# A change to a kernel

A Trainium2 kernel in Tile. Each change is traced through the code before it is run; then its result is given, and at the end why.

## The inputs

From the reference program:

~~~python
D_MODEL = 1024
BATCH = 1
SEQ = 256
DEPTH = 2
GRID_W = 64
CTX_LEN = 256
WIN_H = 8
WIN_W = 16
HD_A = 64
H_A = D_MODEL // 2 // HD_A
H_B = 4
DV_B = D_MODEL // 2 // H_B
DK_B = DV_B // 2
MLSTM_CHUNK = 64
HD_C = 128
H_C = D_MODEL // HD_C
KV_C = max(H_C // 4, 1)
Q_BLOCK = 128
ROPE_THETA = 10000.0
N_EXPERTS = 16
N_GROUPS = 4
EXP_PER_GROUP = N_EXPERTS // N_GROUPS
TOP_K = 2
D_FF_EXPERT = D_MODEL // 2
N_EVEN = (DEPTH + 1) // 2
N_ODD = DEPTH // 2
D_MIX = H_A * HD_A + H_B * DV_B
SIZES_EVEN = (H_A * HD_A, H_A * HD_A, H_A * HD_A,
              H_B * DK_B, H_B * DK_B, H_B * DV_B, H_B * DV_B, 4 * H_B)
D_IN_EVEN = sum(SIZES_EVEN)
SIZES_ODD = (H_C * HD_C, KV_C * HD_C, KV_C * HD_C)
D_IN_ODD = sum(SIZES_ODD)
EPS = 1e-6
NEG_BIG = -1e30
N_HEADS = 8
HEAD_DIM = 128
N_KV_HEADS = 2
ROPE_FRACTION_DIV = 4
ROPE_THETA_2 = 500000.0
IDX_HEADS = 8
IDX_DIM = 64
TOPK_MAX = 256
CONF_WIDTH = D_MODEL
CONF_KERNEL = 31
SC_WIDTH = D_MODEL
SC_KERNEL = 3
FFN_DIM = 2816
def setup_inputs(seed=0):
    out = dict(first_inputs(seed))
    for name, value in second_inputs(seed + 1).items():
        if name != "x":
            out[name + "_2"] = value
    return out
def setup_inputs(seed=0):
    import zlib
    import numpy as np
    out = dict(_drawn_inputs(seed))
    spreads = {}
    factors = {'na_q_norm_g': 8.0,
     'na_k_norm_g': 7.615,
     'na_rpb': 8.0,
     'gqa_q_norm_g': 5.25,
     'gqa_k_norm_g': 5.199,
     'q_norm_g_2': 5.98,
     'k_norm_g_2': 5.862,
     'conf_conv_b_2': 4.98,
     'conf_ln_b_2': 8.0,
     'ffn_conv_b_2': 4.958}
    for name, (base, spread) in spreads.items():
        noise = np.random.default_rng([zlib.crc32(name.encode()), seed]).standard_normal(out[name].shape)
        drawn = base * np.exp(spread * noise) if base else spread * noise
        out[name] = __import__('jax').numpy.asarray(drawn.astype(out[name].dtype))
    for name, factor in factors.items():
        out[name] = (out[name] * factor).astype(out[name].dtype)
    return out
~~~

## The kernel

This version passes the check below. Parts that the changes do not touch are left out, as marked.

~~~python
from contextlib import ExitStack
import numpy as np
import concourse.bass as bass
import concourse.tile as tile
from concourse import mybir
F32 = mybir.dt.float32
F32R = mybir.dt.float32r
BF = mybir.dt.bfloat16
I32 = mybir.dt.int32
AF = mybir.ActivationFunctionType
ALU = mybir.AluOpType
AX = mybir.AxisListType
PSUM = bass.MemoryType.PSUM
P = 128
D = 1024
KD = D // P
# ... lines 17 to 19 left out
class Core:
    def __init__(self, tc, ctx, ins):
        self.tc, self.nc, self.ins = tc, tc.nc, ins
        nc = self.nc
        pool = lambda name, bufs, **kw: ctx.enter_context(tc.tile_pool(name=name, bufs=bufs, **kw))
        self.held = []
        self.splits = []
        self.between = None
# ... lines 28 to 39 left out
        self.ident = c.tile([P, P], F32, name="ident")
# ... lines 41 to 46 left out
        for L in range(2):
# ... lines 48 to 52 left out
    def acc(self, name="acc"):
        return self.acc_p.tile([P, 512], F32, name=name, tag="acc")
    def ps(self, name="ps"):
        return self.ps_p.tile([P, 512], F32, name=name, tag="ps")
    def raw(self, more=None):
        self.turn = (self.turn + 1) % (self.RAW + (self.MORE if more else 0))
        if self.turn < self.RAW:
            return self.raw_p.tile([P, 2, 512], F32, name="raw", tag="raw")
        return more.tile([P, 2, 512], F32, name="rawm", tag="rawm", bufs=self.MORE)
    def load(self, src, n):
        raw = self.raw()
        self.nc.sync.dma_start(raw[:, :, :n], src.rearrange("(k p) n -> p k n", p=P))
        return raw
    def split_w(self, raw, n=512):
        nc = self.nc
        h = self.wh_p.tile([P, 2, 512], F32R, name="wh", tag="wh")
# ... lines 69 to 87 left out
    def lin_tok(self, x, w, n, tiles, outs, raws=None):
# ... lines 89 to 94 left out
    def lin_feat(self, x, w, n, T, out, t0=0, raws=None):
        nk = w.shape[0] // P
        for k0, h, l in self.chunks(w, n, raws):
            for j in range(n // P):
                o, first = out(j)
# ... lines 100 to 120 left out
    def split(self, h, l, src, scale=None):
        nc = self.nc
        if scale is None:
            nc.scalar.copy(h, src)
            nc.vector.tensor_tensor(l, src, h, op=ALU.subtract)
        else:
            nc.scalar.activation(h, src, AF.Copy, scale=scale)
            return nc.vector.scalar_tensor_tensor(l, src, scale, h, op0=ALU.mult, op1=ALU.subtract)
    def transpose(self, out, in_):
        n = in_.partition_size() if hasattr(in_, "partition_size") else in_.shape[0]
        self.nc.tensor.transpose(out, in_, self.ident[:n, :n])
    def rsqrt_small(self, out, ms, n):
        self.nc.gpsimd.tensor_tensor(out, ms, self.mhalf[:, :n], op=ALU.pow)
class Stats:
# ... lines 135 to 140 left out
    def gather(self, x, i=0, place=None):
# ... lines 142 to 144 left out
        last = nc.scalar.activation(sq.rearrange("p (n w) -> p n w", w=256), x, AF.Square)
# ... lines 146 to 151 left out
    def settle(self):
# ... lines 153 to 155 left out
        for i, sq in self.sq.items():
            half = sq[:, :256]
            if sq.shape[1] > 256:
                last = nc.vector.tensor_tensor(half, half, sq[:, 256:], op=ALU.add)
# ... lines 160 to 200 left out
NF = FF // P
# ... lines 202 to 204 left out
    at, n = {}, 0
    for name, w in (("n1", 8), ("cw", 8 * TAPS), ("cb", 8), ("lg", 8), ("lb", 8), ("sw", 24), ("n2", 8), ("qk", 2),
                    ("fw", 3 * 2 * NF), ("fb", 2 * NF)):
        at[name] = (n, w)
# ... lines 209 to 219 left out
def block2_layer(c, L, x, xs, w, st, out=None):
    nc, tc = c.nc, c.tc
    T = 256
    at, ncol = cols2()
# ... lines 224 to 240 left out
                t = s.tile([P, T], F32, name="nt", tag="nt", bufs=3)
# ... lines 242 to 247 left out
        c.between = lambda: next(steps, None)
    def finish(steps):
        c.between = None
        for _ in steps:
            pass
    with ExitStack() as ctx:
# ... lines 254 to 267 left out
        def conv_in(j):
            first = j == 0
# ... lines 270 to 349 left out
        ps = c.ps()
# ... lines 351 to 471 left out
        oh, ol = c.pair2()
# ... lines 473 to 515 left out
                t_ = s.tile([P, T], F32, name="nt", tag="nt", bufs=3)
                nc.vector.scalar_tensor_tensor(t_, conf[:, k, :], g("lg", k), r, op0=ALU.mult, op1=ALU.mult)
# ... lines 518 to 539 left out
    with ExitStack() as ctx:
# ... lines 541 to 543 left out
        fh = s.tile([P, NF, T], F32R, name="fh")
        fl = s.tile([P, NF, T], F32R, name="fl")
        def conv(ps, dst, f0, first):
            u = s.tile([P, 2, T + 2], F32, name="u", tag="u", bufs=2)
            nc.gpsimd.memset(u[:, :, :2], 0.0)
            if first:
# ... lines 550 to 553 left out
            for i in range(2):
                f = f0 + i
                nc.scalar.activation(dst[:, i, :], ps[:, i, :], AF.Identity, bias=g("fb", f), scale=g("fw", 3 * f + 2))
# ... lines 557 to 559 left out
        for j0 in range(0, NF, 4):
# ... lines 561 to 563 left out
            first = j0 == 0
            if first:
                stepwise(steps)
            ba = c.lin_feat2(xs if first else h, w["w_up"][:, c0:c0 + n], n)
            for b in range(n // 256):
                t_ = s.tile([P, 2, T], F32, name="ga", tag="ga", bufs=4)
                conv(ba[b], t_, j0 + 2 * b, first)
                gs.append(t_)
            ba = c.lin_feat2(xs if first else h, w["w_up"][:, FF + c0:FF + c0 + n], n)
            if first:
                finish(steps)
            for b in range(n // 256):
                va = s.tile([P, 2, T], F32, name="va", tag="va", bufs=2)
                conv(ba[b], va, NF + j0 + 2 * b, first)
# ... lines 578 to 581 left out
                c.split(fh[:, k:k + 2, :], fl[:, k:k + 2, :], th)
        if out is not None:
            xt = to_token_major(c, s, x)
            for j in range(2):
                cols = slice(j * 512, j * 512 + 512)
                ba = [c.acc(), c.acc()]
                c.lin_tok((fh, fl), w["w_down"][:, cols], 512, (0, 1), ba)
                for t in range(2):
                    nc.vector.tensor_tensor(xt[t][:, cols], xt[t][:, cols], ba[t], op=ALU.add)
                    nc.sync.dma_start(out[t * P:(t + 1) * P, cols], xt[t][:, cols])
            return None, None
        st, xs = Stats(c), c.pair2()
        for j in range(2):
            ba = c.lin_feat2((fh, fl), w["w_down"][:, j * 512:(j + 1) * 512], 512)
            for b in range(2):
                k = 4 * j + 2 * b
                nc.vector.tensor_tensor(x[:, k:k + 2, :], x[:, k:k + 2, :], ba[b], op=ALU.add)
                scaled(c, xs, x, c.n1[:, L + 1, :], (k, k + 1))
                (st.gather_later if j else st.gather)(x[:, k:k + 2, :])
    return xs, st
def block2_consts(c, pool):
    nc = c.nc
    c.const2 = pool
    part = lambda n: pool.tile([P, KD, 256], F32R, name=n, tag=n)
    c.pair2 = lambda: (part("bh"), part("bl"))
    bh = part("bh")
# ... lines 608 to 611 left out
    return bh, part("bl")
def to_feature_major(c, xt, x, st, i0):
    nc = c.nc
    for t in range(2):
        for j in range(2):
            ps = c.ps()
            for i in range(4):
                c.transpose(ps[:, i * P:(i + 1) * P], xt[:, t, (4 * j + i) * P:(4 * j + i + 1) * P])
# ... lines 620 to 622 left out
def to_token_major(c, pool, x):
    nc = c.nc
    out = []
    for t in range(2):
        xt = pool.tile([P, D], F32, name=f"xt{t}")
        for j in range(2):
# ... lines 629 to 631 left out
            nc.vector.tensor_copy(xt[:, 4 * j * P:(4 * j + 4) * P], ps)
        out.append(xt)
# ... lines 634 to 647 left out
class Mods:
    def __init__(self, c, L):
        self.c, self.L = c, L
        self.m = c.b1.tile([P, 48, 2], F32, name=f"mod{L}")
        self.b = c.b1.tile([P, 48], F32, name=f"adab{L}")
        c.nc.sync.dma_start(self.b, c.ins[f"adab_{L}"])
    def part(self, sc, bank, slots=()):
        c, nc = self.c, self.c.nc
        w = c.ins["ada_w"][self.L]
        o = bank()
        for k in range(KD):
# ... lines 659 to 662 left out
            for g in range(4):
                nc.tensor.matmul(o[32 * g:32 * g + 32, :], c.cs[:, k, :], raw[g // 2][:, g % 2, :], start=k == 0,
                                 stop=k == KD - 1, skip_group_check=True)
            if k < KD - 1:
                yield
        row = c.const.tile([P, 512], F32, name="adarow", tag="sq", bufs=3)
        nc.scalar.copy(row, o)
        pt = c.ps("adat")
        for j in range(4):
            c.transpose(pt[:, j * P:(j + 1) * P], row[:, j * P:(j + 1) * P])
        src = pt.rearrange("p (j g r) -> p g j r", g=4, r=32)[:, :, :, 0:2]
        dst = self.m[:, 16 * sc:16 * sc + 16, :].rearrange("p (g j) r -> p g j r", g=4)
        bias = self.b[:, 16 * sc:16 * sc + 16].rearrange("p (g j) -> p g j", g=4)
        for r in range(2):
            nc.vector.tensor_tensor(dst[:, :, :, r], src[:, :, :, r], bias, op=ALU.add)
# ... lines 678 to 680 left out
    def scale(self, name, i, gain):
        nc = self.c.nc
        a = self.c.b1.tile([P, KD, 2], F32, name=f"{name}{self.L}")
# ... lines 684 to 687 left out
def modulate(c, s, segs, A, mods, shift, put, ring=None):
    for k in range(KD):
        for i, (x, r, rstd) in enumerate(segs):
            if ring is None:
                t = s.tile([P, 256], F32, name="nt", tag="nt", bufs=3)
            else:
                t = ring[:, (k * len(segs) + i) % ring.shape[1], :]
            ins = c.nc.vector.scalar_tensor_tensor(t, x[:, k, :], A[:, k, r:r + 1], rstd, op0=ALU.mult, op1=ALU.mult)
            put(i, k, t, mods.col(shift, k, r))
    return ins.ins
def modulate_split(c, s, segs, A, mods, h):
    nc = c.nc
    def put(i, k, t, b):
        hv, lv = (v[:, k, 256 * i:256 * i + 256] for v in h)
        nc.scalar.activation(hv, t, AF.Identity, bias=b)
        nc.vector.scalar_tensor_tensor(lv, t, b, hv, op0=ALU.add, op1=ALU.subtract)
    modulate(c, s, segs, A, mods, 0, put)
def modulate_normed(c, s, segs, A, mods, h):
    nc = c.nc
    for k, (xn, r, t0) in ((k, seg) for k in range(KD) for seg in segs):
        hv, lv = (v[:, k, t0:t0 + 256] for v in h)
        a, b = A[:, k, r:r + 1], mods.col(0, k, r)
        nc.scalar.activation(hv, xn[:, k, :], AF.Identity, bias=b, scale=a)
        t = s.tile([P, 256], F32, name="nt", tag="nt", bufs=2)
        nc.vector.tensor_scalar(t, xn[:, k, :], a, b, op0=ALU.mult, op1=ALU.add)
        nc.vector.tensor_tensor(lv, t, hv, op=ALU.subtract)
def softmax_rows(c, s, pr, ps, n, scale=None):
# ... lines 715 to 720 left out
    nc.scalar.activation(pr[:, :n], ps[:, :n], AF.Exp, bias=mx, scale=1.0 if scale is None else scale, accum_out=sm)
    nc.vector.reciprocal(sm, sm)
    nc.vector.tensor_scalar(pr[:, :n], pr[:, :n], sm, None, op0=ALU.mult)
def even_mixer(c, s, h, nMr, gq, xl, xc, mods, ada):
    nc, ins = c.nc, c.ins
    W = ins["even_w_in"]
    c.between = lambda: ada(1)
# ... lines 728 to 738 left out
    banks = [c.acc() for _ in range(4)]
# ... lines 740 to 745 left out
    c.split(wgh, wgl, wg)
    o = c.acc()
# ... lines 748 to 750 left out
    nc.scalar.activation(G, o, AF.Identity, bias=cst[:, 2:3])
    ps = c.ps()
# ... lines 753 to 758 left out
    for o, c0 in ((pi, 0), (pf, 64)):
        for p in range(4):
            nc.tensor.matmul(o[0:32, p * P:(p + 1) * P], Gt[:, p, c0:c0 + 32], c.ident, start=True, stop=True,
                             skip_group_check=True)
            nc.tensor.matmul(o[32:64, p * P:(p + 1) * P], Gt[:, order[p], c0 + 32:c0 + 64], rev, start=True,
                             stop=True, skip_group_check=True)
# ... lines 765 to 770 left out
    nc.scalar.activation(e1, e1, AF.Ln, bias=c.ones[:R, 0:1])
# ... lines 772 to 784 left out
    for p in range(4):
        xq = t2((P, 3, R))
        ps = c.ps()
        for i in range(3):
            nc.tensor.transpose(ps[:, i * R:(i + 1) * R], q3[i][:, p * P:(p + 1) * P], c.ident[:R, :R])
# ... lines 790 to 793 left out
    ps = c.ps()
# ... lines 795 to 799 left out
    banks = [c.acc() for _ in range(4)]
# ... lines 801 to 812 left out
    for dst, c0, gain in ((qaT, 0, gqs), (kaT, 512, cst[:, 1:2])):
        banks = [c.acc() for _ in range(4)]
# ... lines 815 to 818 left out
        for t in range(4):
# ... lines 820 to 827 left out
            nc.vector.tensor_tensor(qn, qn, m.unsqueeze(2).to_broadcast((P, 8, 64)), op=ALU.mult)
            qns.append(qn)
        late = dst, qns, gain
    va = s.tile([P, 4, 512], F32, name="va", tag="va")
    banks = [c.acc() for _ in range(4)]
# ... lines 833 to 838 left out
    for hd in range(4):
        ada(2)
        r0 = 64 * (hd % 2)
        if hd % 2 == 0:
            qs, ks = (s.tile([P, 2, 512], F32R, name=n, tag="t4", bufs=3) for n in ("mqs", "mks"))
            for v, j in ((qs, hd // 2), (ks, 2 + hd // 2)):
                c.split(v[:, 0, :], v[:, 1, :], mqk[:, j, :])
        qT, kT = qs[r0:r0 + 64], ks[r0:r0 + 64]
        nb = []
        for d in range(2):
            b = c.ps()
            nc.tensor.matmul(b, c.ident[:8, 4 * d + hd:4 * d + hd + 1].to_broadcast((8, P)), nMr, start=True, stop=True)
            nb.append(b)
        PT = {}
        for jt in range(4):
            i0 = 0 if jt < 2 else 256
            S = c.acc()
            c.mm3(S[:, i0:], [kT[:, a, jt * P:(jt + 1) * P] for a in (0, 1)], [qT[:, a, i0:] for a in (0, 1)], True, True)
            for d in range(2):
# ... lines 858 to 862 left out
                bias = gq[:, jt, 0, 4 * d + hd:4 * d + hd + 1]
                dg = slice(jt * P, (jt + 1) * P)
                nc.vector.tensor_tensor(E[:, dg], nb[d][:, dg], tri[:, d, :], op=ALU.add)
                nc.scalar.activation(E[:, dg], E[:, dg], AF.Exp, bias=bias)
                for a, b in rest:
                    nc.scalar.activation(E[:, a:b], nb[d][:, a:b], AF.Exp, bias=bias)
# ... lines 869 to 873 left out
        for it in range(4):
            num = c.acc()
            for d in range(2):
                js = need[d][it]
                for j in js:
                    p0 = it * P - (0 if j < 2 else 256)
                    nc.tensor.matmul(num[:, 129 * d:129 * d + 129], PT[d, j][:, p0:p0 + P], mv[:, j, hd, :],
# ... lines 881 to 883 left out
            nc.vector.scalar_tensor_tensor(dn, nv[:, :, 128], -1.0, gq[:, it, 2, hd:hd + 5:4], op0=ALU.mult,
# ... lines 885 to 887 left out
            hv = hm[:, it, hd, :]
# ... lines 889 to 891 left out
    banks = [c.acc() for _ in range(4)]
# ... lines 893 to 898 left out
    for t in range(4):
# ... lines 900 to 906 left out
        for hd in range(4):
            nc.vector.scalar_tensor_tensor(y[:, hd, :], hm[:, t, hd, :], m[:, hd:hd + 1], mg_g[:, hd * P:(hd + 1) * P],
# ... lines 909 to 911 left out
        ps = c.ps()
        for j in range(4):
            c.transpose(ps[:, j * P:(j + 1) * P], y[:, j, :])
        c.split(cat[0][:, 4:8, t * P:(t + 1) * P], cat[1][:, 4:8, t * P:(t + 1) * P],
                ps.rearrange("p (j q) -> p j q", q=P), scale=0.5)
    for hp in range(4):
        ada(1)
        qk = s.tile([P, 4, 512], F32R, name="naqk", tag=("mv", "hm")[hp % 2])
        for i, v in enumerate((qaT, kaT)):
            c.split(qk[:, 2 * i, :], qk[:, 2 * i + 1, :], v[:, hp, :])
        for seg in (1, 0):
            nk = 4 if seg else 2
            po = c.ps()
            for i in range(2):
                hd = 2 * hp + i
                r0 = 64 * i
                if seg:
                    bias = t2((P, 2, 256), "nab")
                    nc.sync.dma_start(bias, ins["e_rpb"][hd])
                pT = t4((P, 4, 2, P), "pT")
                for tq in range(2):
                    q0 = 256 * seg + tq * P
                    ps = c.acc()
                    c.mm3(ps[:, :nk * P], [qk[r0:r0 + 64, a, q0:q0 + P] for a in (0, 1)],
                          [qk[r0:r0 + 64, a, :nk * P] for a in (2, 3)], True, True)
                    if seg:
                        nc.vector.tensor_tensor(ps[:, 256:], ps[:, 256:], bias[:, tq, :], op=ALU.add)
# ... lines 939 to 944 left out
                for b in range(nk):
                    nc.tensor.matmul(po[r0:r0 + 64, :256], va[:, b, hd * 64:hd * 64 + 64],
                                     pT[:, b].rearrange("p t q -> p (t q)"), start=b == 0, stop=b == nk - 1,
                                     skip_group_check=True)
            t0 = 256 * seg
            c.split(cat[0][:, hp, t0:t0 + 256], cat[1][:, hp, t0:t0 + 256], po[:, :256])
    c.between = None
    ada(upto=24)
    st = Stats(c)
    for j in range(2):
        banks = [c.acc() for _ in range(4)]
        c.lin_feat(cat, ins["even_w_out"][:, j * 512:(j + 1) * 512], 512, 512, lambda i: (banks[i], True))
        for i in range(4):
            k = 4 * j + i
            for x, r, t0 in ((xc, 1, 0), (xl, 0, 256)):
                nc.vector.scalar_tensor_tensor(x[:, k, :], banks[i][:, t0:t0 + 256], mods.col(2, k, r), x[:, k, :],
# ... lines 961 to 963 left out
NE, FE = 16, 512
LATE = 2
AHEAD = 5
def rest_of_experts(c, s, L, segs, mods, hd, oh, wk, pk, overi, nt):
    nc, tc, ins = c.nc, c.tc, c.ins
    T = nt * P
    w1, w3, w2 = (ins[n][L] for n in ("exp_w1", "exp_w3", "exp_w2"))
    rest_d = c.dram.tile([NE, T], F32, name=f"rest{L}")
    flag = nc.values_load(overi[0:1, 0:1], min_val=0, max_val=1)
    with tc.If(flag > 0):
        rest = s.tile([P, nt, NE], F32, name="rest", tag="beats")
        part = s.tile([P, nt, NE], F32, name="restp", tag="rank")
        w = s.tile([P, 2, nt], F32, name="restw")
        nc.vector.tensor_scalar(w, pk, float(P), None, op0=ALU.is_ge)
        nc.vector.tensor_tensor(w, wk, w, op=ALU.mult)
        for k in range(2):
            nc.vector.tensor_tensor(part if k else rest, oh[:, k], w[:, k].unsqueeze(2).to_broadcast((P, nt, NE)),
                                    op=ALU.mult)
        nc.vector.tensor_tensor(rest, rest, part, op=ALU.add)
        ps = c.ps()
        for t in range(nt):
            c.transpose(ps[:NE, t * P:(t + 1) * P], rest[:, t, :])
        rr = s.tile([NE, T], F32, name="restr", tag="mtf")
        nc.vector.tensor_copy(rr, ps[:NE, :T])
        nc.sync.dma_start(rest_d[:, :], rr)
        with tc.For_i(0, NE, 1) as e:
# ... lines 990 to 998 stand in the diff
                        c.transpose(ps[:, i * P:(i + 1) * P], row[:, (4 * j + i) * P:(4 * j + i + 1) * P])
                    nc.vector.tensor_copy(hT[:, 4 * j:4 * j + 4, :], ps.rearrange("p (i q) -> p i q", q=P))
                a, b = c.acc(), c.acc()
                for o, w in ((a, w1), (b, w3)):
                    for k in range(KD):
# ... lines 1004 to 1017 stand in the diff
                for j in range(2):
                    o = c.acc()
                    for k in range(4):
                        wt = s.tile([P, FE], F32, name="restm", tag="mtf")
# ... lines 1022 to 1028 stand in the diff
                        c.transpose(ps[:, i * P:(i + 1) * P], y[:, i * P:(i + 1) * P])
                    for i in range(4):
                        k = 4 * j + i
                        nc.vector.scalar_tensor_tensor(x[:, k, t0:t0 + P], ps[:, i * P:(i + 1) * P], mods.col(5, k, r),
                                                       x[:, k, t0:t0 + P], op0=ALU.mult, op1=ALU.add)
def zeros(c, L, T, zero):
    nc = c.nc
    yd = c.dram.tile([2 * T, D], F32, name=f"yd{L}")
    nc.gpsimd.memset(zero, 0.0)
    for i in range(2 * T // P):
        nc.sync.dma_start(yd[i * P:(i + 1) * P, :].rearrange("p (a n) -> p a n", a=2),
                          zero.unsqueeze(1).to_broadcast((P, 2, 512)))
    return yd
def moe(c, s, L, segs, mods, A, st, yd, later):
    nc, tc, ins = c.nc, c.tc, c.ins
    T = 256 * len(segs)
    nt = T // P
    w1, w3, w2 = (ins[n][L] for n in ("exp_w1", "exp_w3", "exp_w2"))
    c.MORE = 20 if later else 19
    rw = s.tile([P, KD, 32], F32, name="rw")
    nc.sync.dma_start(rw, ins["m_rw"])
    mc = s.tile([P, 2 * NE + 12 + 2 * P], F32, name="mc")
    nc.sync.dma_start(mc, ins["m_cst"])
    rb = mc[:, 0:NE]
    tokp = mc[:, NE:NE + 12].rearrange("p (a t) -> p a t", a=3)
    slot = mc[:, NE + 12:NE + 12 + P]
    pick = mc[:, NE + 12 + 2 * P:]
    cr = c.ps()
    for k in range(KD):
# ... lines 1058 to 1069 stand in the diff
    rstds = st.rstd(0, len(segs))
    made = []
# ... lines 1072 to 1084 stand in the diff
    nc.vector.tensor_copy(ub, mc[:, NE + 12 + P:NE + 12 + 2 * P])
    ob = s.tile([P, P], BF, name="ob")
    nc.gpsimd.memset(ob, 1.0)
    small = lambda n, *w, dt=F32: s.tile([P, *w, nt, NE], dt, name=n)
    beats = s.tile([P, nt * 4, 16], F32, name="beats")
    nc.gpsimd.memset(beats, 0.0)
    sc, sl = small("sc"), small("sl")
    known = nc.scalar.activation(sc, lg[:, :nt * NE].rearrange("p (t e) -> p t e", e=NE), AF.Tanh, scale=0.5).ins
    hd = c.dram.tile([T, D], F32, name=f"hd{L}")
    xts = []
    for t in range(nt):
# ... lines 1096 to 1106 stand in the diff
    tt = nc.vector.tensor_tensor
    nc.vector.tensor_scalar(sc, sc, 0.5, 0.5, op0=ALU.mult, op1=ALU.add)
    tt(sl, sc, rb.unsqueeze(1).to_broadcast((P, nt, NE)), op=ALU.add)
    pr = sl.rearrange("p t (g a b) -> p (t g) a b", a=2, b=2)
    hi = s.tile([P, nt * 4, 2], F32, name="hi")
    tt(hi, pr[:, :, :, 0], pr[:, :, :, 1], op=ALU.max)
    two = s.tile([P, nt * 4, 2], F32, name="two")
    tt(two, pr[:, :, :, 0], pr[:, :, :, 1], op=ALU.add)
    gs, g2 = (s.tile([P, nt * 4], F32, name=n) for n in ("gs", "g2"))
# ... lines 1116 to 1127 left out
    tt(fg, fg, fh2.rearrange("p t h -> p (t h)").unsqueeze(2).to_broadcast((P, nt * 2, 2)), op=ALU.mult)
# ... lines 1129 to 1131 left out
    for e, f, op in ((2, 0, ALU.is_ge), (0, 2, ALU.is_gt)):
        tt(ab[:, :, e:e + 2, f:f + 2], v[:, :, f:f + 2].unsqueeze(2).to_broadcast(shp),
           v[:, :, e:e + 2].unsqueeze(3).to_broadcast(shp), op=op)
# ... lines 1135 to 1139 left out
    oh = small("oh", 2)
    g16 = lambda a: a.rearrange("p t (g e) -> p (t g) e", g=4)
    fgb = fg.rearrange("p h b -> p (h b)").unsqueeze(2).to_broadcast((P, nt * 4, 4))
    nc.vector.scalar_tensor_tensor(g16(both), rank, 1.5, fgb, op0=ALU.is_lt, op1=ALU.mult)
    for k in range(2):
        nc.vector.scalar_tensor_tensor(g16(oh[:, k]), rank, float(k), fgb, op0=ALU.is_equal, op1=ALU.mult)
    pp = c.ps()
    for t in range(nt + 1):
        for j in range(min(t + 1, nt)):
            nc.tensor.matmul(pp[:, t * NE:(t + 1) * NE], ub if j == t else ob, both[:, j, :], start=j == 0,
                             stop=j == min(t, nt - 1), skip_group_check=True)
    q0 = s.tile([P, nt], F32, name="q0")
    nc.vector.scalar_tensor_tensor(q0, pp[:, 0:nt * NE:NE], 1.0, both[:, :, 0], op0=ALU.add, op1=ALU.mult)
# ... lines 1153 to 1176 stand in the diff
    nc.vector.tensor_tensor(rk[:, :, :, 1, :], oh, tokp[:, 1:3, :nt].unsqueeze(3).to_broadcast(shp), op=ALU.mult)
    tp = small("tp", 2)
    nc.vector.tensor_tensor(tp, oh, pp[:, :nt * NE].rearrange("p (t e) -> p t e", e=NE).unsqueeze(1).to_broadcast(shp),
                            op=ALU.mult)
    pk = s.tile([P, 2, nt], F32, name="pk")
    nc.vector.tensor_reduce(pk, tp, axis=AX.X, op=ALU.add)
    po = c.ps()
    sbs = [s.tile([P, nt, P], F32R, name="slotb", tag=t) for t in ("fh", "fl")]
    sb = []
    for n, (k, t) in enumerate((k, t) for k in range(2) for t in range(nt)):
        b = sbs[k][:, t, :]
        nc.vector.tensor_scalar(b, slot, pk[:, k, t:t + 1], None, op0=ALU.is_equal)
        nc.tensor.matmul(po[:, :2 * NE], b, rk[:, k, t].rearrange("p a e -> p (a e)"), start=n == 0,
                         stop=n == 2 * nt - 1, skip_group_check=True)
        sb.append((b, k, t))
# ... lines 1192 to 1200 left out
    overi = s.tile([1, 1], I32, name="overi")
    nc.vector.tensor_copy(overi, over[0:1, 1:2])
    ws = small("ws", 2)
    nc.vector.tensor_tensor(ws, oh, sc.unsqueeze(1).to_broadcast(shp), op=ALU.mult)
    wk = s.tile([P, 2, nt], F32, name="wk")
    nc.vector.tensor_reduce(wk, ws, axis=AX.X, op=ALU.add)
    den = s.tile([P, nt], F32, name="den")
    nc.vector.tensor_tensor(den, wk[:, 0], wk[:, 1], op=ALU.add)
    nc.vector.reciprocal(den, den)
    nc.vector.tensor_tensor(wk, wk, den.unsqueeze(1).to_broadcast((P, 2, nt)), op=ALU.mult)
    nc.vector.tensor_tensor(ws, oh, wk.unsqueeze(3).to_broadcast(shp), op=ALU.mult)
    wsr = small("wsr", 2, 2, dt=F32R)
    nc.scalar.copy(wsr[:, 0], ws)
    nc.vector.tensor_tensor(wsr[:, 1], ws, wsr[:, 0], op=ALU.subtract)
    fh, fl = (s.tile([P, 4, P], F32R, name=n, tag=n) for n in ("fh", "fl"))
    th = s.tile([P, FE], F32, name="mth")
    def part(w, k):
        raw = c.raw(s)
        v = raw if w.shape[-1] == 512 else raw.rearrange("p a n -> p (a n)").unsqueeze(1)
        c.lastload = nc.sync.dma_start(v, w.rearrange("(p k a) n -> k p a n", k=4, p=P)[k]).ins
        return raw
    parts = lambda w: [lambda k=k: part(w, k) for k in range(4)]
    queue = []
    for e in range(NE + 1):
        if e < NE:
            queue += parts(w1[e]) + parts(w3[e])
        if e > 0:
            queue += parts(w2[e - 1])
    c.turn = c.RAW - 1
    ready = []
    for i in range(c.RAW + c.MORE):
        with tc.issue_after(c.lastload) if i >= c.MORE else ExitStack():
            ready.append(queue.pop(0)())
    def take():
# ... lines 1235 to 1241 stand in the diff
                                     bounds_check=T - 1, oob_is_err=False)
    def tokens(e):
        xg = xgs[e % 3]
        for j in range(2):
            ps = c.ps()
            for i in range(4):
                c.transpose(ps[:, i * P:(i + 1) * P], xg[:, (4 * j + i) * P:(4 * j + i + 1) * P])
            split_tokens(j, ps)
        if e + 2 < NE:
            gather(e + 2)
        return xh, xl
    def up(e, x, last):
        a, b = c.acc(), c.acc()
        c.lin_tok(x, w1[e], 512, (0,), (a,), raws=take)
        if last is not None:
            last = features(last)
# ... lines 1258 to 1260 left out
        f = s.tile([P, FE], F32, name="mtf", tag="mtf")
        q = lambda a: a.rearrange("t (p i) -> t p i", i=4)
        nc.vector.tensor_tensor(f.rearrange("t (i p) -> t p i", i=4), q(th), q(b), op=ALU.mult)
        return f, last
    def features(f):
        ps = c.ps()
        for i in range(4):
            c.transpose(ps[:, i * P:(i + 1) * P], f[:, i * P:(i + 1) * P])
        c.split(fh, fl, ps.rearrange("p (i q) -> p i q", q=P), scale=0.5)
        return fh, fl
    done = [None, None]
    def down(e, fh, fl):
        o = [c.acc(), c.acc()]
        for k in range(4):
            wh, wl = c.split_w(take())
            for j in range(2):
                done[0] = c.mm3(o[j], (fh[:, k, :], fl[:, k, :]), (wh[:, j, :], wl[:, j, :]), k == 0, k == 3)
        w = wsl[:, e:e + 1]
        if e < NE - LATE:
            y = s.tile([P, D], F32, name="ye", tag="xt", bufs=2)
            for j in range(2):
                nc.scalar.activation(y[:, j * 512:(j + 1) * 512], o[j], AF.Copy, scale=w)
            scatter(e, y)
        else:
            yh, yl = (s.tile([P, D], F32R, name=n, tag="rawm", bufs=c.MORE) for n in ("yh", "yl"))
            for j in range(2):
                done[1] = c.split(yh[:, j * 512:(j + 1) * 512], yl[:, j * 512:(j + 1) * 512], o[j], scale=w)
            return yh, yl
# ... lines 1289 to 1296 stand in the diff
        for t in range(nt):
            g = []
            for k in range(2):
                g.append(c.raw().rearrange("p a b -> p (a b)"))
                nc.sync.dma_start(g[k], rows[t, :, k])
            gs.append(g)
    x, f = (xh, xl), None
    ys = []
    for e in range(NE):
        f, last = up(e, x, f)
        if e == 0:
            pw = c.ps()
            for a in range(2):
                for n, (b, k, t) in enumerate(sb):
                    nc.tensor.matmul(pw[:, :NE], b, wsr[:, a, k, t], start=a == n == 0, stop=a == 1 and n == 2 * nt - 1,
                                     skip_group_check=True)
            wsl = s.tile([P, NE], F32, name="wsl")
            nc.vector.tensor_copy(wsl, pw[:, :NE])
        if e + 1 < NE:
            x = tokens(e + 1)
        if e > 0:
            ys.append(down(e - 1, *last))
        if e == NE - LATE:
            rows_back()
            which = s.tile([P, LATE, T], F32R, name="which", tag="rawm", bufs=c.MORE)
            for i in range(LATE):
                for t in range(nt):
                    nc.vector.tensor_scalar(which[:, i, t * P:(t + 1) * P], slot, float(P * t), lastt[:, i:i + 1],
                                            op0=ALU.add, op1=ALU.is_equal)
    f = features(f)
    ys.append(down(NE - 1, *f))
    ys = ys[NE - LATE:]
    for g in gs:
        with tc.issue_after(done[1].ins if g is gs[-1] else c.splits[-1]):
            nc.vector.tensor_tensor(g[0], g[0], g[1], op=ALU.add)
    def first_sum(k, ts):
        for t in ts:
            nc.tensor.matmul(banks[k][:, t * P:(t + 1) * P], gs[t][0][:, k * P:(k + 1) * P], c.ident, start=t == 0,
                             stop=False, skip_group_check=True)
    st = Stats(c)
    banks = []
    with tc.issue_after(done[0].ins):
        banks += [(c.ps if k < 3 else c.acc)() for k in range(AHEAD)]
# ... lines 1340 to 1342 left out
        for k in range(KD):
            if k >= AHEAD:
                banks.append(c.acc())
                first_sum(k, range(nt))
            ps = banks[k]
            for i, yy in enumerate(ys):
                for a, y in enumerate(yy):
                    nc.tensor.matmul(ps[:, :T], y[:, k * P:(k + 1) * P], which[:, i, :], start=False,
                                     stop=i == LATE - 1 and a == 1, skip_group_check=True)
            for i, (x, r) in enumerate(segs):
                nc.vector.scalar_tensor_tensor(x[:, k, :], ps[:, 256 * i:256 * i + 256], mods.col(5, k, r), x[:, k, :],
                                               op0=ALU.mult, op1=ALU.add)
            if k % 2:
                for i, (x, r) in enumerate(segs):
# ... lines 1357 to 1361 left out
    if not later:
        c.held = [(st.settle().ins, q.ins)] * 3
    return st
def odd_mixer(c, s, xl, xc, st, mods, A, ada):
    nc, ins = c.nc, c.ins
# ... lines 1367 to 1378 left out
    h.append(s.tile([P, KD, 512], F32R, name="hl"))
    rstds = st.rstd(0, 2)
    modulate_split(c, s, ((xc, 1, rstds[0]), (xl, 0, rstds[1])), A, mods, h)
# ... lines 1382 to 1385 left out
    for a in range(2):
        bc = lambda v: v.unsqueeze(1).to_broadcast((P, 2, v.shape[-1]))
# ... lines 1388 to 1391 left out
    def heads(pv, n, a, t, dst, m=None):
# ... lines 1393 to 1412 left out
        bc = lambda v: v.unsqueeze(1).to_broadcast((P, n, v.shape[-1]))
# ... lines 1414 to 1418 left out
    c.between = lambda: ada(1)
    banks = [c.acc() for _ in range(4)]
# ... lines 1421 to 1437 left out
    for j in range(2):
        banks = [c.acc() for _ in range(2)]
# ... lines 1440 to 1447 left out
    c.between = None
    for hd in range(8):
        ada(2)
        if hd == 1:
            queries(1)
        g0 = hd // 4
        pT = pTs[hd % 3]
        for tq in range(2):
            ps = c.acc()
            nc.tensor.matmul(ps, qT[:, hd, tq * P:(tq + 1) * P], kT[:, g0, :], start=True, stop=True)
            pr = t2((P, 512))
            softmax_rows(c, s, pr, ps, 512, qm[:, tq, hd:hd + 1])
# ... lines 1460 to 1467 left out
        c.split(cat[0][:, hd, :], cat[1][:, hd, :], po[:, :256])
    ada(upto=40)
    st = Stats(c)
    for j in range(2):
        banks = c.lin_feat2(cat, ins["odd_w_out"][:, j * 512:(j + 1) * 512], 512)
        for i in range(4):
            k = 4 * j + i
            nc.vector.scalar_tensor_tensor(xl[:, k, :], banks[i // 2][:, i % 2, :], mods.col(2, k, 0), xl[:, k, :],
                                           op0=ALU.mult, op1=ALU.add)
            st.add(0, xl[:, k:k + 1, :])
# ... lines 1478 to 1497 left out
def layout2(inp, L):
    v = lambda n: np.asarray(inp[n + "_2"])[L]
# ... lines 1500 to 1507 left out
def layout1(inp):
# ... lines 1509 to 1511 left out
    for L in range(2):
        out[f"adab_{L}"] = chan(v("ada_b")[L])
        out[f"gains_{L}"] = np.concatenate([chan(v("norm_mix_g")[L]), chan(v("norm_ffn_g")[L])], axis=1)
    w = v("even_w_in")[0]
    place = {0: 0, 1: 64, 2: 32, 3: 96}
    wg = np.zeros((D, P), np.float32)
# ... lines 1518 to 1560 left out
def program(tc, ins, out):
    nc = tc.nc
    with ExitStack() as ctx:
        c = Core(tc, ctx, ins)
        xl = c.act.tile([P, KD, 256], F32, name="xl")
        with ExitStack() as b1:
            c.b1 = b1.enter_context(c.tmp_pool(name="b1"))
            xc = c.b1.tile([P, KD, 256], F32, name="xc")
            with c.tmp_pool(name="even") as s:
# ... lines 1570 to 1572 left out
                xt = []
                for n, tag in (("ctx", "hm"), ("x", "va")):
                    xt.append(s.tile([P, 2, D], F32, name="xt", tag=tag))
                    nc.sync.dma_start(xt[-1], ins[n].rearrange("(t p) n -> p t n", p=P))
                silu_cols(c)
                gains = []
                for L in range(2):
                    g = c.b1.tile([P, 16], F32, name=f"gains{L}")
                    nc.sync.dma_start(g, ins[f"gains_{L}"])
                    gains.append(g)
                mods = [Mods(c, 0), Mods(c, 1)]
                st = Stats(c)
                for i, x in enumerate((xc, xl)):
                    to_feature_major(c, xt[i], x, st, 2 * i)
# ... lines 1587 to 1590 left out
                first = mods[0].part(0, c.acc, slots)
                for _ in range(4):
                    next(first)
                xn = []
                for i, x in enumerate((xc, xl)):
                    r = st.rstd(2 * i)[0]
                    xn.append(s.tile([P, KD, 256], F32, name=f"xn{i}", tag=("mqk", "mv")[i]))
                    for k in range(KD):
                        nc.vector.tensor_tensor(xn[i][:, k, :], x[:, k, :], r, op=ALU.mult)
                for _ in first:
                    pass
                A = mods[0].scale("A", 1, gains[0][:, 0:8])
                modulate_normed(c, s, ((xn[0], 1, 0), (xn[1], 0, 256)), A, mods[0], h)
                bank = lambda: c.st_p.tile([P, 512], F32, name="ada", tag="st")
                later = (None for m, i in ((0, 1), (0, 2), (1, 0), (1, 1), (1, 2)) for _ in mods[m].part(i, bank))
# ... lines 1606 to 1611 left out
                st, yd = even_mixer(c, s, h, nMr, gq, xl, xc, mods[0], ada)
            A = mods[0].scale("B", 4, gains[0][:, 8:16])
            with c.tmp_pool(name="moe0") as s:
                st = moe(c, s, 0, [(xc, 1), (xl, 0)], mods[0], A, st, yd, False)
            A = mods[1].scale("A", 1, gains[1][:, 0:8])
            with c.tmp_pool(name="odd") as s:
                st, yd = odd_mixer(c, s, xl, xc, st, mods[1], A, ada)
            A = mods[1].scale("B", 4, gains[1][:, 8:16])
            with c.tmp_pool(name="moe1") as s:
                st = moe(c, s, 1, [(xl, 0)], mods[1], A, st, yd, True)
        xs = block2_consts(c, ctx.enter_context(c.tmp_pool(name="const2")))
        c.held = scaled(c, xs, xl, c.n1[:, 0, :], range(KD))[5:0:-2]
        for L in range(2):
            w = {n: ins[n][L] for n in W2}
            w["cols"], w["qkg"] = ins[f"cols_{L}"], ins[f"qkg_{L}"]
            xs, st = block2_layer(c, L, xl, xs, w, st, out if L == 1 else None)
def host_arrays(inputs):
# ... lines 1629 to 1637 left out
    for L in range(2):
        for n, a in layout2(inputs, L).items():
            arrays[f"{n}_{L}"] = a
    return {n: np.ascontiguousarray(a) for n, a in arrays.items()}
def kernel(**inputs):
# ... lines 1643 to 1646 left out
    ins = {n: nc.dram_tensor(f"in_{n}", a.shape, mybir.dt.from_np(a.dtype), kind="ExternalInput").ap()
           for n, a in arrays.items()}
    out = nc.dram_tensor("out", (256, D), F32, kind="ExternalOutput").ap()
# ... lines 1650 to 1652 left out
    return np.asarray(r.results[0]["out"]).reshape(1, 256, D)
~~~

## The check

Each version is built for the chip and then run in the instruction-level simulator with its race detector on. The run must end, and the outputs must be finite and agree with the reference within bounds. A version can fail by a data race, a semaphore race, a deadlock, NaN or inf, wrong values, a read of memory that it has not written, or a refusal by the build. The simulator fills memory that was never written with NaN and refuses most reads of bytes that still belong to an earlier tile. Tile gives a tile its slot at its first write; tiles of one tag take their slots in the order in which the code first writes them, while other ready work may be reordered; a deadlock over slots is found when the kernel is built.

## Change 1, to the kernel above

~~~diff
--- before.py
+++ after.py
@@ -990,9 +990,9 @@
             wc = s.tile([P, nt], F32, name="restc")
             nc.sync.dma_start(wc, rest_d[bass.ds(e, 1), :].rearrange("o (t p) -> p (o t)", p=P))
             for t in range(nt):
-                row = s.tile([P, D], F32, name="resth", tag="xt", bufs=2)
+                row = s.tile([P, D], F32, name="resth", tag="xg1")
                 nc.sync.dma_start(row, hd[t * P:(t + 1) * P, :])
-                hT = s.tile([P, KD, P], F32, name="resthT", tag="xt", bufs=2)
+                hT = s.tile([P, KD, P], F32, name="resthT", tag="xg2")
                 for j in range(2):
                     ps = c.ps()
                     for i in range(4):
@@ -1004,14 +1004,14 @@
                         wt = s.tile([P, FE], F32, name="restm", tag="mtf")
                         nc.sync.dma_start(wt, w[bass.ds(e, 1), :, :].rearrange("o (p k) n -> k p (o n)", k=KD)[k])
                         nc.tensor.matmul(o, hT[:, k, :], wt, start=k == 0, stop=k == KD - 1)
-                f = s.tile([P, FE], F32, name="restf", tag="xt", bufs=2)
+                f = s.tile([P, FE], F32, name="restf", tag="xg1")
                 nc.scalar.activation(f, a, AF.Tanh, scale=0.5)
                 nc.vector.scalar_tensor_tensor(f, f, 1.0, a, op0=ALU.add, op1=ALU.mult)
                 nc.vector.scalar_tensor_tensor(f, f, 0.5, b, op0=ALU.mult, op1=ALU.mult)
                 ps = c.ps()
                 for i in range(4):
                     c.transpose(ps[:, i * P:(i + 1) * P], f[:, i * P:(i + 1) * P])
-                fT = s.tile([P, 4, P], F32, name="restt", tag="xt", bufs=2)
+                fT = s.tile([P, 4, P], F32, name="restt", tag="xg2")
                 nc.vector.tensor_copy(fT, ps.rearrange("p (i q) -> p i q", q=P))
                 x, r = segs[t // 2]
                 t0 = (t % 2) * P
@@ -1022,7 +1022,7 @@
                         nc.sync.dma_start(wt, w2[bass.ds(e, 1), k * P:(k + 1) * P, j * 512:(j + 1) * 512]
                                           .rearrange("o p n -> p (o n)"))
                         nc.tensor.matmul(o, fT[:, k, :], wt, start=k == 0, stop=k == 3)
-                    y = s.tile([P, FE], F32, name="resty", tag="xt", bufs=2)
+                    y = s.tile([P, FE], F32, name="resty", tag="xg1")
                     nc.scalar.activation(y, o, AF.Copy, scale=wc[:, t:t + 1])
                     ps = c.ps()
                     for i in range(4):
@@ -1058,12 +1058,6 @@
         nc.tensor.matmul(cr[:NE, 0:2], rw[:, k, :NE], mods.m[:, 24 + k, :], start=k == 0, stop=k == KD - 1)
     crs = s.tile([NE, 2], F32, name="crs")
     nc.vector.tensor_copy(crs, cr[:NE, 0:2])
-    lg = c.acc()
-    lgt = lambda t: lg[:, t * NE:(t + 1) * NE]
-    for t in range(nt):
-        r = segs[t // 2][1]
-        nc.tensor.matmul(lgt(t), crs[:, r:r + 1].to_broadcast((NE, P)), c.ident[:NE, :NE], start=t == 0, stop=False,
-                         skip_group_check=True)
     hh = [s.tile([P, 2, T], F32, name="hT", tag=t) for t in ("xg0", "xg1", "xg2", "xh")]
     hT = lambda k, cols: hh[k // 2][:, k % 2, cols]
     ring = s.tile([P, 4 if nt > 2 else 3, 256], F32, name="nt", tag="nt")
@@ -1072,13 +1066,18 @@
     part = [c.acc() for _ in segs]
     def put(i, k, u, b):
         g = 32 * (k % 4)
-        made.append(nc.tensor.matmul(part[i][g:g + 32, :256], rw[:, k, :], u, start=k < 4, stop=k >= 4,
-                                     skip_group_check=True).ins)
-        nc.scalar.activation(hT(k, slice(256 * i, 256 * i + 256)), u, AF.Identity, bias=b)
+        nc.tensor.matmul(part[i][g:g + 32, :256], rw[:, k, :], u, start=k < 4, stop=k >= 4, skip_group_check=True)
+        made.append(nc.scalar.activation(hT(k, slice(256 * i, 256 * i + 256)), u, AF.Identity, bias=b).ins)
     last = modulate(c, s, [(x, r, rstds[i]) for i, (x, r) in enumerate(segs)], A, mods, 3, put, ring)
     sg = s.tile([P, T], F32, name="sg", tag="mtf")
     for i in range(len(segs)):
         nc.vector.tensor_copy(sg[:, 256 * i:256 * i + 256], part[i][:, :256])
+    lg = c.acc()
+    lgt = lambda t: lg[:, t * NE:(t + 1) * NE]
+    for t in range(nt):
+        r = segs[t // 2][1]
+        nc.tensor.matmul(lgt(t), crs[:, r:r + 1].to_broadcast((NE, P)), c.ident[:NE, :NE], start=t == 0, stop=False,
+                         skip_group_check=True)
     for t in range(nt):
         nc.tensor.matmul(lgt(t), sg[:, t * P:(t + 1) * P], pick, start=False, stop=True, skip_group_check=True)
     ub = s.tile([P, P], BF, name="ub")
@@ -1096,11 +1095,10 @@
         xt = s.tile([P, D], F32, name="xt", tag=("xt", "xt", "nt", "xg0")[t], **({"bufs": 2} if t < 2 else {}))
         xv = xt.rearrange("t (j p) -> t p j", j=KD)
         for j in range(2):
+            ps = c.ps() if (2 * t + j) % 2 else c.acc()
+            for i in range(4):
+                c.transpose(ps[:, i * P:(i + 1) * P], hT(4 * j + i, slice(t * P, (t + 1) * P)))
             with tc.issue_after(made[-1]):
-                ps = c.ps()
-                for i in range(4):
-                    c.transpose(ps[:, i * P:(i + 1) * P], hT(4 * j + i, slice(t * P, (t + 1) * P)))
-            with tc.issue_after(known):
                 nc.scalar.copy(xv[:, 64 * j:64 * j + 64, :], ps.rearrange("t (p j) -> t p j", j=KD))
         nc.gpsimd.dma_start(hd[t * P:(t + 1) * P, :], xt)
         xts.append(xt)
@@ -1153,24 +1151,23 @@
     hot = s.tile([P, nt, P], F32, name="hot", tag="mtf")
     for t in range(nt):
         placed = nc.vector.tensor_scalar(hot[:, t, :], slot, 1.0, q0[:, t:t + 1], op0=ALU.add, op1=ALU.is_equal).ins
-    c.held = [(placed,)] * 2 + [(last, made[-1])]
-    first = []
-    for j in range(2):
+    c.held = [(placed,)] * 2 + [(last, known)]
+    xh, xl = (s.tile([P, KD, P], F32R, name=n, tag=n) for n in ("xh", "xl"))
+    def split_tokens(j, ps):
+        c.split(xh[:, 4 * j:4 * j + 4, :], xl[:, 4 * j:4 * j + 4, :], ps.rearrange("p (i q) -> p i q", q=P))
+    def first_tokens(j):
         ps = c.ps()
         for i in range(4):
             for t in range(nt):
                 nc.tensor.matmul(ps[:, i * P:(i + 1) * P], xts[t][:, (4 * j + i) * P:(4 * j + i + 1) * P], hot[:, t, :],
                                  start=t == 0, stop=t == nt - 1, skip_group_check=True)
-        first.append(ps)
-    xh, xl = (s.tile([P, KD, P], F32R, name=n, tag=n) for n in ("xh", "xl"))
-    def split_tokens(j, ps):
-        c.split(xh[:, 4 * j:4 * j + 4, :], xl[:, 4 * j:4 * j + 4, :], ps.rearrange("p (i q) -> p i q", q=P))
-    for j in range(2):
-        split_tokens(j, first[j])
+        split_tokens(j, ps)
+    first_tokens(0)
     xgs = [None] * 3
-    for i in (1, 2, 0):
-        xgs[i] = s.tile([P, D], F32, name=f"xg{i}", tag=f"xg{i}")
-        nc.gpsimd.memset(xgs[i], 0.0)
+    def places(*which):
+        for i in which:
+            xgs[i] = s.tile([P, D], F32, name=f"xg{i}", tag=f"xg{i}")
+            nc.gpsimd.memset(xgs[i], 0.0)
     shp = (P, 2, nt, NE)
     rk = s.tile([P, 2, nt, 2, NE], F32R, name="rk")
     nc.vector.tensor_tensor(rk[:, :, :, 0, :], oh, tokp[:, 0, :nt].unsqueeze(1).unsqueeze(3).to_broadcast(shp), op=ALU.mult)
@@ -1235,7 +1232,6 @@
         if queue and len(ready) < c.RAW + c.MORE:
             ready.append(queue.pop(0)())
         return ready.pop(0)
-    rest_of_experts(c, s, L, segs, mods, hd, oh, wk, pk, overi, nt)
     def gather(e):
         nc.gpsimd.indirect_dma_start(out=xgs[e % 3], out_offset=None, in_=hd[:, :],
                                      in_offset=bass.IndirectOffsetOnAxis(ap=idx[:, e:e + 1], axis=0),
@@ -1289,8 +1285,15 @@
     def scatter(e, y):
         nc.gpsimd.indirect_dma_start(out=yd[:, :], out_offset=bass.IndirectOffsetOnAxis(
             ap=idx[:, NE + e:NE + e + 1], axis=0), in_=y, in_offset=None, bounds_check=2 * T - 1, oob_is_err=False)
+    rest_of_experts(c, s, L, segs, mods, hd, oh, wk, pk, overi, nt)
+    places(1, 2)
     gather(1)
     gather(2)
+    c.between = lambda: between()
+    def between():
+        c.between = None
+        first_tokens(1)
+        places(0)
     rows = yd.rearrange("(t p k) d -> t p k d", p=P, k=2)
     gs = []
     def rows_back():
~~~

### Trace

1. The hunks, in the diff's order.
- Hunk 1 (`rest_of_experts`): `row` moves from tag `xt` to `xg1`, and `hT` from `xt` to `xg2`.
- Hunk 2: `f` goes to `xg1` and `fT` to `xg2`. The `wt` tiles keep tag `mtf`.
- Hunk 3: `y` goes to `xg1`.
- Hunk 4 (`moe`): `lg = c.acc()` and its bias matmuls are cut from before `hh`.
- Hunk 5: `made` now holds ScalarE activations. The `lg` block stands after the `sg` copies.
- Hunk 6: the token transposes alternate `c.acc()` and `c.ps()`, and their copies follow `made[-1]` in place of `known`.
- Hunk 7: `c.held` ends in `(last, known)`. Placement of tokens is split into `first_tokens(0)` now and `first_tokens(1)` later. The `xgs` memsets become `places(...)`.
- Hunks 8 and 9: `rest_of_experts` moves behind `scatter`. `places(1, 2)` and the gathers follow. `between` runs `first_tokens(1)` and `places(0)` inside the first weight product.

2. Hunks 1 to 3, sizes. `row`, `hT` and the `xg` tiles are each 1024 fp32, which is 4096 bytes. `f`, `fT` and `y` are 2048 bytes. `hh` at T=512 is 2·512·4 = 4096 bytes. For T=256 `hh` is 2048 bytes, but `xgs` under the same tags is 4096. No tag grows.

3. Hunks 1 to 3, lifetimes with one slot per tag. On one trip, `row` (`xg1`) is read by the eight transposes into `hT` (`xg2`). Next `f` takes `xg1`, with `row` already read. `fT` takes `xg2` after the sixteen matmuls on `hT`. `y` for j=0 takes `xg1` after the transposes of `f`, and `y` for j=1 follows the transposes of the first `y`. Every earlier tile's last reader stands before the next tile's first write, and the last trip is the same.
The tile that held `xg1` before is `hh[1]`, whose last readers are the token transposes. The tile after is `xgs[1]`, first written by `places(1, 2)` below the block. These tags close.

4. Hunks 4 and 5: does `lg` still seed correctly? The first matmul at t=0 has `start` true and writes all 128 partitions, so it clears the bank's bits. The columns for t=1..3 find clear bits and overwrite, and the `pick` matmuls then add. `crs` and `c.ident` are written earlier. Nothing reads `lg` before `known`. The move keeps the group whole in its own bank.

5. Hunk 5, `made`. `tc.issue_after(made[-1])` adds edges only from instructions on that instruction's engine. That engine is now ScalarE, and the block holds only `nc.scalar.copy`. The edge points backwards in program order, so it makes no cycle.

6. Hunk 6, banks. With nt=4 the `acc` tiles are `part[0]`, `part[1]`, `lg`, then one per t for j=0. The passing code holds four `acc` banks at once (`banks = [c.acc() for _ in range(4)]`), so there are at least four slots. The j=0 tiles for t=0..3 then take the fourth slot, then those of `part[0]`, `part[1]` and `lg`, or whichever frees. `part` is read by the `sg` copies and `lg` by `known`, both above the loop. No later instruction holds them, so this closes.

7. Hunk 6, `xts`. Tile `xts[3]` has tag `xg0`, the tag of `hh[0]`. Its first write is the copy for t=3, j=0, whose transposes are the last readers of `hT(0..1)`. `xgs[0]` then needs `xts[3]` released. Its readers now include `first_tokens(1)`, and `places(0)` stands after that call. The order fits.

8. Hunk 7, `xh`. `first_tokens(0)` writes `xh[:, 0:4]` and `xl[:, 0:4]`. Who writes 4:8 before `up(0, ...)` reads them? `between` does, if `chunks` calls it between the first weight chunks. A chunk carries two k indices (`raw` is `[P, 2, 512]`), so k=4 is met in the third chunk. The lines of `chunks` and `lin_tok` are left out, so the exact call point is not settled here.

9. Hunks 7 and 9, what `first_tokens(1)` still reads after the move: `xts[t]` and `hot[:, t, :]`. The tags are `xt`, `xt`, `nt`, `xg0` for the first and `mtf` for the second:
`hot = s.tile([P, nt, P], F32, name="hot", tag="mtf")`.
Before the change both halves of the tokens were placed ahead of `rest_of_experts`, so `hot` was finished there. Now the call order is `first_tokens(0)`, `rest_of_experts`, `places(1, 2)`, gathers, and then `first_tokens(1)` from `between`. Does anything in between take those tags?

10. For `xt`, all five tiles of the block have left the tag. `ye` comes in `down(0)`, after `up(0)` and `up(1)`. For `nt` and `xg0`, the block uses neither. These close.

11. For `mtf`, the block still has
`rr = s.tile([NE, T], F32, name="restr", tag="mtf")`, written by `nc.vector.tensor_copy(rr, ps[:NE, :T])`, and the `wt` tiles `tag="mtf"` inside the loop. All are first written before `first_tokens(1)` in the code. How many slots has `mtf`? No `mtf` tile gives `bufs`, while tags meant to rotate in these pools say so (`tag="xt", bufs=2`, `tag="va", bufs=2`, `bufs=c.MORE`). The body of `tmp_pool` is left out. A default of one fits all of these: the large single tiles such as `fh` of `[P, NF, T]` carry no count, and a default of two would make the explicit `bufs=2` needless.

12. With one slot, the chain for layer 0 is as follows. `hot` took the slot at its first `tensor_scalar`. It is released only when all its accessors are done, and the last is the matmul of `first_tokens(1)` at i=3, t=3. `rr` needs the slot inside `with tc.If(flag > 0)`. That unit cannot be interleaved with instructions outside it, and tiles of one tag take the slot in code order. The matmuls that would release `hot` are traced after the If unit, inside the first product of `up(0)`, so they cannot run in its middle.

13. Might those matmuls be moved ahead of the If? They need a fresh `c.ps()`. That tile is first written after the `ps` tiles that the block itself writes under the same tag, among them the one that `rr` copies from. By the order of first writes within a tag, the matmuls of `first_tokens(1)` come after the block's `ps` tiles, and the block cannot finish without `rr`. The cycle is thus closed: `rr` waits for `hot`, `hot` for `first_tokens(1)`, and that for the block.
That the flag may be 0 at run time does not help, because slots are assigned when the kernel is built, with the body traced either way.

14. Remaining places. The gathers: `places(1, 2)` writes `xgs[1]` and `xgs[2]` before `gather(1)` and `gather(2)`. `xgs[0]` is first used by `gather(3)` from `tokens(1)`, after `up(0)`. `c.held` names `known`, defined above. GpSimd touches only SBUF in `memset`. No further fault appears.

15. Weighing. The missed `mtf` tag is met at build, in layer 0's `moe`, on every schedule. The author moved the `xt` tiles out of the way of the still-live `xts` but left `rr` and `wt` on the tag of the still-live `hot`. The unseen default `bufs` of `tmp_pool` is the main uncertainty. The forecast is a slot deadlock found while the kernel is built.

Verdict before the run: it deadlocks (chance of passing: 10 in 100).

### Result

The version deadlocked.

~~~text
DeadlockException: Deadlock detected!
Tile wh_4303 (needed by I-4305, InstTensorCopy from kernel.py::74) is waiting for a slot of tag 'wh' (without tag= or offset=, a tile's tag is its name) of pool 'wh' (bufs=3); all of that tag's slots are held by wh_4246, wh_4279, wh_4291.
Tile xg0_4275 (needed by I-4276, InstMemset from kernel.py::1170) is waiting for a slot of tag 'xg0' (without tag= or offset=, a tile's tag is its name) of pool 'moe0' (bufs=1); all of that tag's slots are held by xt_3498.
Tile restr_3721 (needed by I-3707, BassTileConditionalBlock from kernel.py::973) is waiting for a slot of tag 'mtf' of pool 'moe0' (bufs=1); all of that tag's slots are held by hot_3560.
Tile rawm_4313 (needed by I-4314, InstDMACopy from kernel.py::1217) is waiting for a slot of tag 'rawm' (without tag= or offset=, a tile's tag is its name) of pool 'moe0' (bufs=19); all of that tag's slots are held by rawm_3644, rawm_3646, rawm_3648, rawm_3650, rawm_3652, rawm_3654, rawm_3656, rawm_3658, rawm_3660, rawm_3662, rawm_3664, rawm_3666, rawm_3668, rawm_3670, rawm_3672, rawm_3674, rawm_4277, rawm_4289, rawm_4301.
Tile raw_4585 (needed by I-4586, InstDMACopy from kernel.py::1217) is waiting for a slot of tag 'raw' (without tag= or offset=, a tile's tag is its name) of pool 'raw' (bufs=8); all of that tag's slots are held by raw_3676, raw_3678, raw_3680, raw_3682, raw_3684, raw_3686, raw_3688, raw_3690.
If the tiles on a line above must be live at the same time, raise bufs= for their tag or give some of them another tag.
  line 1653, in kernel: with tile.TileContext(nc) as tc:
~~~

## Trying a fix

Steps 11 to 13 found it: `restr_3721` waits for `mtf` of pool `moe0` (bufs=1), held by `hot_3560`; `xt_3498` stays in `xg0`. Tag `mth` fits `hot`: its `th` is first written after the first product, and no block tile uses it.

~~~diff
--- before.py
+++ after.py
@@ -1149,5 +1149,5 @@
     q0 = s.tile([P, nt], F32, name="q0")
     nc.vector.scalar_tensor_tensor(q0, pp[:, 0:nt * NE:NE], 1.0, both[:, :, 0], op0=ALU.add, op1=ALU.mult)
-    hot = s.tile([P, nt, P], F32, name="hot", tag="mtf")
+    hot = s.tile([P, nt, P], F32, name="hot", tag="mth")
     for t in range(nt):
         placed = nc.vector.tensor_scalar(hot[:, t, :], slot, 1.0, q0[:, t:t + 1], op0=ALU.add, op1=ALU.is_equal).ins
~~~

`rr` and `wt` then follow `sg` in `mtf`. `hot` takes 2048 bytes at nt=4, as `th` does, so no tag grows. `th` likely takes its first write from the finished `a`, which needs `xh[:, 4:8]` and so the last reads of `hot`. The remaining risks are a left-out use of `mth` and a PSUM or ordering fault that the deadlock hid. Both look smaller than the fault cured. Chance of passing: 84 in 100.

The patched version passed the check.

The run confirms that moving `hot` off `mtf` removes the deadlock, and the check found no second fault behind it; the patched version was not run on a chip. The patch cures the fault and keeps every hunk. The choice of `mth` rests partly on left-out lines: the first write of `th` and the bodies of `lin_tok` and `chunks` are not printed, so it is inferred, and only agrees with the pass, that `th` is first written from the finished `a`, after the last reads of `hot`, and that no left-out tile stands in the way in `mth`. Giving `rr` and `wt` the tag `mth` instead would be another place to mend, not tried here.

## Why change 1 failed

The rule comes from the stated slot order and the message. A tile keeps its slot until its last reader is done, and the conditional block is scheduled as one unit. A reader that must come after the block therefore cannot free a slot that the block needs. Before the change both halves of the tokens were placed ahead of `rest_of_experts`, so `hot` had no reader left when the block asked for its tag.

On a chip. The build stops while the instructions are being ordered, so no program exists and nothing reaches a chip.

The trace in hindsight. The forecast was right. Steps 9, 11, 12 and 13 decided it, and they hold. Step 11 inferred one slot for `mtf` from the explicit `bufs=2` elsewhere, because the body of `tmp_pool` is left out; the message prints bufs=1 and settles the main doubt of step 15. Step 8 left open where `chunks` calls `between`. The message does not name that point, but the patched version keeps the scheme and passes, so the second half of `xh` and `xl` is written in time. Step 7 named the dependence of `xg0` on `first_tokens(1)`, which the message shows as a follower.

To carry over. When a read of a tile is deferred past a block that Tile schedules as one unit, list every tag the block still writes and check each against the tiles the deferred code keeps alive, including tags the change did not touch.
